# A change to a kernel

A Trainium2 kernel in Tile. Each change is traced through the code before it is run; then its result is given, and at the end why.

## The inputs

From the reference program:

~~~python
D_MODEL = 1024
BATCH = 1
SEQ = 256
DEPTH = 2
GRID_W = 64
CTX_LEN = 256
N_MIXERS = 3
N_LAYERS_A = (DEPTH + 2) // N_MIXERS
N_LAYERS_B = (DEPTH + 1) // N_MIXERS
N_LAYERS_C = DEPTH // N_MIXERS
N_MOD = 6
HEAD_DIM = 64
N_HEADS = D_MODEL // (2 * HEAD_DIM)
V_HEAD_DIM = 2 * HEAD_DIM
Q_BLOCK = 128
ROPE_THETA = 10000.0
D_FF = 4 * D_MODEL
HYENA_EMB_DIM = 33
HYENA_FILTER_ORDER = 64
HYENA_SHORT_WIDTH = 3
HYENA_DECAY_TARGET = 1e-2
HYENA_FAST_DECAY_PCT = 0.3
HYENA_SLOW_DECAY_PCT = 1.5
CONV_WIDTH = 31
NORM_EPS = 1e-6
LN_EPS = 1e-5
DEPTH_2 = 1
MIX = D_MODEL // 2
GM_CHUNK = 128
GM_GROUPS = 4
GM_GW = MIX // GM_GROUPS
CONV_WIDTH_2 = 4
LRU_BLOCKS = 8
LRU_BW = MIX // LRU_BLOCKS
LRU_C = 8.0
N_HEADS_2 = 8
HEAD_DIM_2 = MIX // N_HEADS_2
N_KV = 2
HPG = N_HEADS_2 // N_KV
CMP_LEN = 32
CMP_STRIDE = 16
SLC_LEN = 64
SLC_TOPN = 8
WIN = 512
NSA_Q = N_HEADS_2 * HEAD_DIM_2
NSA_KV = N_KV * HEAD_DIM_2
POOL_WINDOWS = (2, 4, 8, 16)
POOL_GROUPS = len(POOL_WINDOWS)
EPS = 1e-6
def setup_inputs(seed=0):
    out = dict(first_inputs(seed))
    for name, value in second_inputs(seed + 1).items():
        if name != "x":
            out[name + "_2"] = value
    return out
def setup_inputs(seed=0):
    import zlib
    import numpy as np
    out = dict(_drawn_inputs(seed))
    spreads = {}
    factors = {'hy_b_short': 2.827,
     'hy_b_out': 29.431,
     'gm_norm_g_2': 32.541,
     'gm_b_2': 27.744,
     'lru_ba_2': 64.0,
     'lru_bx_2': 51.35,
     'cmp_pe_2': 59.614,
     'pool_scale_2': 22.033,
     'router_b_group_2': 56.104,
     'router_b_expert_2': 42.949,
     'final_norm_g_2': 8.366,
     'attn_subln': 3.244,
     'hy_b_in': 4.776,
     'conv_b_2': 6.045,
     'lru_wa_2': 3.603,
     'norm2_g_2': 8.0}
    for name, (base, spread) in spreads.items():
        noise = np.random.default_rng([zlib.crc32(name.encode()), seed]).standard_normal(out[name].shape)
        drawn = base * np.exp(spread * noise) if base else spread * noise
        out[name] = jnp.asarray(drawn.astype(out[name].dtype))
    for name, factor in factors.items():
        out[name] = (out[name] * factor).astype(out[name].dtype)
    return out
~~~

## The kernel

This version passes the check below. Parts that the changes do not touch are left out, as marked.

~~~python
import math
from contextlib import ExitStack
import numpy as np
import concourse.bass as bass
import concourse.tile as tile
from concourse import mybir
from concourse._compat import with_exitstack
F32 = mybir.dt.float32
F32R = mybir.dt.float32r
BF16 = mybir.dt.bfloat16
I32 = mybir.dt.int32
AF = mybir.ActivationFunctionType
ALU = mybir.AluOpType
AX = mybir.AxisListType
PSUM = bass.MemoryType.PSUM
D = 1024
# ... lines 17 to 22 stand in the diff
    p = np.arange(128)
    t = np.arange(256)
    out = {}
    inv = (10000.0 ** (-np.arange(16, dtype=f64) / 16)).astype(np.float32).astype(f64)
# ... lines 27 to 33 left out
    th = 2 * np.pi / 512 * (k + 0.5)
    fwd = np.outer(t, th)
# ... lines 36 to 39 left out
    out["idft"] = np.concatenate([rows(c.T / 256), rows(s.T / 256)], 1)
# ... lines 41 to 50 left out
    out["cvalid"] = ok.any(1).astype(f64).reshape(2, 128).T
# ... lines 52 to 68 left out
    ww = (np.float32(2.0 * math.pi) * t.astype(np.float32) / np.float32(256)).astype(np.float32)
    f = np.linspace(1e-4, 15, 16, dtype=np.float32)
    fw = (f[:, None] * ww[None, :]).astype(np.float32).astype(f64)
# ... lines 72 to 79 left out
    cols, at = [], {}
    o = 0
    for name, v in out.items():
        v = np.ascontiguousarray(v, dtype=np.float32)
        at[name] = (o, v.shape[1])
        o += v.shape[1]
        cols.append(v)
    return np.ascontiguousarray(np.concatenate(cols, 1)), at
_CONST, _AT = _host_consts()
class Kernel:
    def __init__(self, ctx, tc, a, cst, out, dbg=None):
        self.tc, self.nc, self.a, self.cst, self.out = tc, tc.nc, a, cst, out
        self.dbg = dbg or {}
        P = lambda name, bufs, **kw: ctx.enter_context(tc.tile_pool(name=name, bufs=bufs, **kw))
        self.cp = P("cp", 1)
        self.sp = P("sp", 4)
        self.raw_st = ExitStack()
        self.rawp = self.raw_st.enter_context(self.pool("rawp", 3, side="right"))
        self.hip = P("hip", 5)
        self.lop = P("lop", 5)
        self.acc = P("acc", 2, space=PSUM)
        self.psp = P("psp", 4, space=PSUM)
# ... lines 102 to 107 stand in the diff
        return self.psp.tile([128, 512], F32, name="ps")
    def c_dram(self, name, p=128):
        o, n = _AT[name]
        return self.cst[0:p, o:o + n]
    def const(self, name, p=128, pool=None, eng=None):
        o, n = _AT[name]
        t = (pool or self.cp).tile([128, n], F32, name="c_" + name)
        (eng or self.nc.scalar).dma_start(t[0:p, :], self.cst[0:p, o:o + n])
# ... lines 116 to 123 stand in the diff
            v = v.rearrange("p (a b) -> p a b", a=src.shape[1])
        self.nc.sync.dma_start(v, src)
        return t
    def split(self, hi, lo, src, scale=None):
        nc = self.nc
        if scale is None:
            nc.scalar.activation(hi, src, AF.Copy)
            nc.vector.tensor_sub(lo, src, hi.bitcast(F32))
# ... lines 132 to 139 stand in the diff
        for h in range(2):
            hi = self.hip.tile([128, 1024], F32R, name="whi")
            lo = self.lop.tile([128, 1024], F32R, name="wlo")
            if by == "c":
                v = rv[:, :, h * (b // 2):(h + 1) * (b // 2)]
                n = a
            else:
                v = rv[:, h * (a // 2):(h + 1) * (a // 2), :]
                n = a // 2
            hv, lv = (t.rearrange("p (a b) -> p a b", a=n) for t in (hi, lo))
            self.split(hv, lv, v)
            out.append((hv, lv))
        return out
    def mm3(self, out, lh, ll, rh, rl, start, stop, **kw):
        m = self.nc.tensor.matmul
        m(out, lh, rh, start=start, stop=False, **kw)
        m(out, lh, rl, start=False, stop=False, **kw)
        m(out, ll, rh, start=False, stop=stop, **kw)
    def small(self, n, name, p=128):
        return self.sp.tile([128, n], F32, name=name)
    def rstd(self, ss, n, name, scale=1.0 / D, eps=1e-6):
        r = self.small(n, name + "_r")
        self.nc.gpsimd.tensor_scalar(r, ss, scale, eps, op0=ALU.mult, op1=ALU.add)
        q = self.small(n, name + "_q")
        self.nc.gpsimd.tensor_tensor(q, r, self.mhalf[:, 0:n], op=ALU.pow)
        return q
    def evac(self, out, src):
        self.nc.scalar.activation(out, src, AF.Copy)
# ... lines 168 to 172 left out
    def setup(self):
        nc, a = self.nc, self.a
        cp = self.cp
        r0 = cp.tile([128, 128], F32, name="r0")
        r1 = cp.tile([128, 128], F32, name="r1")
        r2 = cp.tile([128, 128], F32, name="r2")
        for r in (r0, r1, r2):
# ... lines 180 to 184 left out
        self.h = cp.tile([128, 2, D], F32, name="h")
# ... lines 186 to 191 left out
        ident = cp.tile([128, 128], F32, name="ident")
        nc.gpsimd.memset(ident, 1.0)
        nc.gpsimd.affine_select(ident, ident, pattern=[[1, 128]], base=0, channel_multiplier=-1,
                                compare_op=ALU.is_equal, fill=0.0)
        self.ident = ident
        self.ones = cp.tile([128, 128], F32, name="ones")
        nc.vector.memset(self.ones, 1.0)
        self.mhalf = cp.tile([128, 16], F32, name="mhalf")
        nc.vector.memset(self.mhalf, -0.5)
        self.r0, self.r1, self.r2 = r0, r1, r2
        th = cp.tile([16, 128], F32, name="cth")
        nc.scalar.activation(th, r0[0:16, :], AF.Tanh, scale=0.5)
        nc.vector.scalar_tensor_tensor(th, th, 1.0, r0[0:16, :], op0=ALU.add, op1=ALU.mult)
        nc.vector.tensor_scalar(r0[0:16, :], th, 0.5, None, op0=ALU.mult)
        self.k0 = cp.tile([128, 128], F32, name="k0")
        self.k1 = cp.tile([128, 128], F32, name="k1")
        self.k2 = cp.tile([128, 128], F32, name="k2")
        pt = self.ps()
        nc.tensor.transpose(pt[:, 0:128], r0, ident)
        nc.vector.tensor_copy(self.k0, pt[:, 0:128])
    def setup_late(self):
        nc, a = self.nc, self.a
        r1, r2 = self.r1, self.r2
        q = nc.gpsimd
        rw = lambda ap: ap.rearrange("(k p) -> k p", p=128)
        q.dma_start(r1[0:24, :], rw(a["hy_b_in"][0]))
        q.dma_start(r1[24:96, :], a["hy_w_short"][0].rearrange("w (k p) -> (w k) p", p=128))
        q.dma_start(r1[96:120, :], rw(a["hy_b_short"][0]))
        q.dma_start(r2[0:8, :], rw(a["norm1_g_2"][0]))
        q.dma_start(r2[8:24, :], a["conv_w_2"][0].rearrange("w (k p) -> (w k) p", p=128))
        q.dma_start(r2[24:28, :], rw(a["conv_b_2"][0]))
        q.dma_start(r2[28:32, :], rw(a["lru_ba_2"][0]))
# ... lines 224 to 229 stand in the diff
        for r, k in ((r1, self.k1), (r2, self.k2)):
            pt = self.ps()
            nc.tensor.transpose(pt[:, 0:128], r, self.ident)
            nc.vector.tensor_copy(k, pt[:, 0:128])
    def mod_first(self, pool):
        nc, a = self.nc, self.a
        w = a["w_mod"][0].rearrange("(k p) n -> p k n", p=128)
        ps = [self.ps() for _ in range(2)]
        am = [pool.tile([128, D], F32, name=f"am{i}") for i in range(2)]
        for kc in range(8):
            raw = self.raw(w[:, kc, 0:2048])
            for n in range(2):
                nc.tensor.matmul(ps[n][0:2, :], self.k0[:, kc:16:8], raw[:, n * 512:n * 512 + 512],
                                 start=(kc == 0), stop=(kc == 7))
            for i in range(2):
                sc = self.k0[:, 8 * i + kc:8 * i + kc + 1]
                if kc == 0:
                    nc.vector.tensor_scalar(am[i], raw[:, 1024:2048], sc, None, op0=ALU.mult)
                else:
                    nc.vector.scalar_tensor_tensor(am[i], raw[:, 1024:2048], sc, am[i], op0=ALU.mult, op1=ALU.add)
# ... lines 250 to 252 left out
        pt = self.ps()
# ... lines 254 to 257 left out
        for c in range(8):
            nc.tensor.transpose(pt[:, 2 * c:2 * c + 2], m[:, c * 128:c * 128 + 128], self.ident[0:2, 0:2])
        sh, G = [], []
        for i in range(2):
            s = self.cp.tile([128, 8], F32, name=f"sh0_{i}")
            g = self.cp.tile([128, 8], F32, name=f"g0_{i}")
# ... lines 264 to 266 left out
            sh.append(s)
            G.append(g)
        return sh, G
    def mod_gen(self, l, j, gain=None, gate=None):
        nc, a = self.nc, self.a
        acc = self.gp.tile([128, D], F32, name="macc")
        nc.gpsimd.memset(acc, 0.0)
        nc.sync.dma_start(acc[0:1, :], a["b_mod"][l:l + 1, j * D:j * D + D])
        w = a["w_mod"][l].rearrange("(k p) n -> p k n", p=128)
        if gate is not None:
            g = self.gp.tile([128, D], F32, name="gate")
            nc.sync.dma_start(g, self.bcast(l * D, gate, D))
        for k2 in range(4):
            raw = self.raw(w[:, 2 * k2:2 * k2 + 2, j * D:j * D + D])
            for i in range(2):
                k = 2 * k2 + i
                nc.vector.scalar_tensor_tensor(acc, raw[:, i * D:i * D + D], self.k0[:, k:k + 1], acc,
# ... lines 284 to 317 left out
    def side(self, gen):
# ... lines 319 to 330 left out
    def xhat(self, src, x, t):
        nc = self.nc
        ss = self.small(1, "ss")
        nc.scalar.activation(x[:, t], src[:, t], AF.Square, accum_out=ss)
        r = self.rstd(ss, 1, "rs")
        nc.vector.tensor_scalar(x[:, t], src[:, t], r, None, op0=ALU.mult)
# ... lines 337 to 339 left out
    def post(self, acc, t, gate):
# ... lines 341 to 344 left out
        ss = self.small(1, "ssp")
        nc.scalar.activation(junk, y, AF.Square, accum_out=ss)
# ... lines 347 to 349 left out
    def norm_u(self, src, t, G, sh, hi, lo, col=0):
        nc, tr = self.nc, self.tr
        junk = tr.tile([128, D], BF16, name="junk")
        ss = self.small(2, "ss")
# ... lines 354 to 360 left out
        nc.vector.tensor_scalar(dg, self.ident, r, None, op0=ALU.mult)
        cs = slice(col + t * 128, col + t * 128 + 128)
        for q in range(2):
            pt = self.ps()
            for i in range(4):
                kc = 4 * q + i
                nc.tensor.matmul(pt[:, i * 128:i * 128 + 128], src[:, t, kc * 128:kc * 128 + 128], dg, start=True, stop=True)
            for i in range(4):
                kc = 4 * q + i
# ... lines 370 to 383 left out
    def units(self, acc, us, first=False, last=False, tmajor=False):
        order = [(i, t) for t in range(2) for i in range(len(us))] if tmajor else \
            [(i, t) for i in range(len(us)) for t in range(2)]
        for i, t in order:
            hi, lo, wh, wl = us[i]
            ts = slice(t * 128, t * 128 + 128)
            for h in range(2):
                hs = slice(h * 512, h * 512 + 512)
# ... lines 392 to 396 left out
    def proj_t(self, ps, w, hi, lo, cols=slice(0, 256)):
# ... lines 398 to 422 left out
    def diff_attention(self, pool, uhi, ulo):
# ... lines 424 to 434 left out
        lp = pool.tile([128, 2, 64], F32, name="lp", bufs=1)
# ... lines 436 to 438 left out
        nc.vector.tensor_reduce(ls, lp, axis=AX.X, op=ALU.add)
# ... lines 440 to 453 left out
        def project(hp):
# ... lines 455 to 478 left out
            for h in range(2):
                for t in (2, 3, 0, 1):
                    ts = slice(t * 128, t * 128 + 128)
                    for kk in range(4):
                        kc = 4 * h + kk
# ... lines 484 to 489 left out
        def attend(hp, q, k, v, oT):
# ... lines 491 to 530 left out
            ss = self.small(4, "sso")
            on = pool.tile([128, 4, 128], F32, name="on", bufs=1)
# ... lines 533 to 569 left out
    def mlp(self, l, kfp=None):
# ... lines 571 to 573 left out
        with self.pool(f"mlp{l}", 2) as pool:
# ... lines 575 to 585 left out
            hT = {}
            def stage_in(j):
# ... lines 588 to 596 left out
                hi = pool.tile([128, 2, 256], F32R, name="hhi", bufs=3)
                lo = pool.tile([128, 2, 256], F32R, name="hlo", bufs=3)
# ... lines 599 to 618 left out
    def filters(self, pool, kf):
        nc, a, tc = self.nc, self.a, self.tc
        k2 = self.k2
# ... lines 622 to 626 left out
        wo = self.rawp.tile([128, 2048], F32, name="raw")
# ... lines 628 to 654 left out
        draw = self.rawp.tile([128, 2048], F32, name="raw")
# ... lines 656 to 658 left out
        for half in range(2):
# ... lines 660 to 676 left out
            for i, op in ((0, ALU.add), (1, ALU.subtract)):
                x = pool.tile([128, 2, 512], F32, name="fsum")
                nc.vector.tensor_tensor(x, hf, hb, op=op)
                hi = pool.tile([128, 2, 512], F32R, name="fhi")
                lo = pool.tile([128, 2, 512], F32R, name="flo")
# ... lines 682 to 692 left out
    def hyena(self, kf):
# ... lines 694 to 697 left out
        with ExitStack() as st:
# ... lines 699 to 710 left out
            def table(name):
                thi = dp.tile([128, 2, 2, 256], F32R, name=name + "hi")
                tlo = dp.tile([128, 2, 2, 256], F32R, name=name + "lo")
# ... lines 714 to 729 left out
            def vx(half):
                for c2 in range(2):
                    cc = half * 4 + c2 * 2
                    zs = {}
                    for part in (1, 2):
                        ww = self.weight(w[:, :, part * D + cc * 128:part * D + cc * 128 + 256], "c")
# ... lines 736 to 749 left out
            def x0s(c2):
                ww = self.weight(w[:, :, c2 * 256:c2 * 256 + 256], "c")
# ... lines 752 to 755 left out
            def dft(half):
                thi, tlo = tabs["dft"]
                yh, yl = [], []
                cs = slice(half * 512, half * 512 + 512)
                for i in range(2):
                    yh.append(dp.tile([128, 2, 512], F32R, name=f"yh{i}"))
                    yl.append(dp.tile([128, 2, 512], F32R, name=f"yl{i}"))
# ... lines 763 to 778 left out
            def idft(half, y):
                thi, tlo = tabs["idft"]
                yh, yl = y
                res = []
                for c2 in range(2):
# ... lines 784 to 795 left out
                    hi = zp.tile([128, 2, 256], F32R, name="gyh")
                    lo = zp.tile([128, 2, 256], F32R, name="gyl")
                    self.split(hi.rearrange("p a b -> p (a b)"), lo.rearrange("p a b -> p (a b)"), s)
                    res.append((cc, (hi, lo)))
# ... lines 800 to 830 left out
    def hybrid(self):
        nc, a = self.nc, self.a
        k2 = self.k2
# ... lines 834 to 836 left out
        with ExitStack() as st:
            pool = st.enter_context(self.pool("hb"))
            wp = st.enter_context(self.pool("hbw", 2))
# ... lines 840 to 842 left out
            ys = {}
            for b in range(4):
                ys[b] = (pool.tile([128, 4, 256], F32R, name=f"ybh{b}"), pool.tile([128, 4, 256], F32R, name=f"ybl{b}"))
            for t in range(2):
                self.norm_u(self.h, t, k2[:, 0:8], None, uhi, ulo)
# ... lines 848 to 883 stand in the diff
                    nc.scalar.activation(th, ps, AF.Tanh, scale=0.5)
                    if dp % 2 == 0:
                        wbr = self.weight(wb[b][:, :, dp * 256:dp * 256 + 512], "c")
                    pb = self.ps()
                    yh, yl = ys[b]
# ... lines 889 to 895 left out
                    if n == 0:
                        nc.vector.scalar_tensor_tensor(mg[:, dp], th, 1.0, pb, op0=ALU.add, op1=ALU.mult)
                    else:
                        nc.vector.scalar_tensor_tensor(th, th, 1.0, pb, op0=ALU.add, op1=ALU.mult)
                        nc.vector.tensor_add(mg[:, dp], mg[:, dp], th)
                    if n == 3:
                        mh = ep.tile([128, 2, 256], F32R, name=f"mhi{dp}")
                        ml = ep.tile([128, 2, 256], F32R, name=f"mlo{dp}")
                        self.split(mh.rearrange("p a b -> p (a b)"), ml.rearrange("p a b -> p (a b)"), mg[:, dp], scale=0.5)
# ... lines 905 to 912 left out
            for b in range(4):
                self.dump(f"y{b}h", ys[b][0])
                self.dump(f"y{b}l", ys[b][1])
            for t in range(2):
# ... lines 917 to 923 stand in the diff
        ww = self.weight(w[:, :, col:col + 256], "c")
        ps = self.ps()
        for i in range(2):
            self.proj_t(ps[:, i * 256:i * 256 + 256], ww[i], uhi, ulo)
            self.tick()
        return ps
    def gelu2(self, out, ps, wp):
        nc = self.nc
        s = wp.tile([128, 512], F32, name="g0")
        nc.scalar.activation(s, ps, AF.Square)
# ... lines 934 to 936 left out
        nc.vector.scalar_tensor_tensor(out, s, 1.0, ps, op0=ALU.add, op1=ALU.mult)
    def flat_split(self, y, sl, src, scale=None):
        hi, lo = (t[:, sl, :].rearrange("p a b -> p (a b)") for t in y)
        self.split(hi, lo, src, scale)
    def nsa_in(self, pool):
# ... lines 942 to 944 left out
        ps = [self.ps() for _ in range(2)]
        for k4 in range(2):
            raw = self.raw(w[:, 4 * k4:4 * k4 + 4, 2048:2560])
            for h in range(2):
                whi = self.hip.tile([128, 1024], F32R, name="whi")
                wlo = self.lop.tile([128, 1024], F32R, name="wlo")
                for k in range(2):
                    ks = slice(k * 512, k * 512 + 512)
                    rs = slice(h * 1024 + k * 512, h * 1024 + k * 512 + 512)
                    self.split(whi[:, ks].rearrange("p (c g d) -> p g c d", c=4, g=2),
                               wlo[:, ks].rearrange("p (c g d) -> p g c d", c=4, g=2),
                               raw[:, rs].rearrange("p (g c d) -> p g c d", c=4, g=2))
                for c in range(4):
                    dst = ps[c // 2][:, (c % 2) * 256:(c % 2) * 256 + 256]
                    for k in range(2):
                        lh, ll = (x[:, k * 512 + c * 128:k * 512 + c * 128 + 128] for x in (whi, wlo))
                        kc = 4 * k4 + 2 * h + k
                        self.mm3(dst, lh, ll, uhi[:, kc, :], ulo[:, kc, :], start=(kc == 0 and c % 2 == 0),
                                 stop=(kc == 7), skip_group_check=True)
# ... lines 964 to 966 left out
        for i in range(3):
            t = pool.tile([128, 2, 256], F32, name=f"kv{i}")
            ps = self.hproj(2560 + 256 * i)
            self.evac(t.rearrange("p a b -> p (a b)"), ps)
            kv.append(t)
        return qT, kv
    def nsa(self, pool, wp, y, qT, kv):
        nc, a = self.nc, self.a
        w, uhi, ulo = self.hb
        ident = self.ident
# ... lines 977 to 979 left out
        src = a["cmp_pe_2"][0].rearrange("c l d -> (c l) d")
# ... lines 981 to 991 left out
        pt = self.ps()
# ... lines 993 to 997 left out
        for c in range(2):
            w1 = self.rawp.tile([128, 2048], F32, name="raw")
# ... lines 1000 to 1002 left out
            src = kv[0][:, c, :].rearrange("p (n l) -> p n l", l=16)
# ... lines 1004 to 1021 left out
        hs, xs = hid[:, :, 0:15], x[:, :, 0:15]
        nc.scalar.activation(hs, hv, AF.Square)
        nc.vector.tensor_scalar(hs, hs, 0.044715, 1.0, op0=ALU.mult, op1=ALU.add)
        nc.vector.tensor_mul(hs, hs, hv)
        nc.scalar.activation(hs, hs, AF.Tanh, scale=GELU_C)
        nc.vector.scalar_tensor_tensor(hs, hs, 1.0, hv, op0=ALU.add, op1=ALU.mult)
        nc.vector.tensor_scalar(xs, hs, 0.5, None, op0=ALU.mult)
# ... lines 1029 to 1139 left out
        def values(c, g, eT):
# ... lines 1141 to 1148 left out
            hs = slice((j % 2) * 64, (j % 2) * 64 + 64)
# ... lines 1150 to 1175 left out
    def lru(self, pool, wp, y):
        nc, a = self.nc, self.a
        k2 = self.k2
# ... lines 1179 to 1198 left out
        for nm in ("lru_wa_2", "lru_wx_2"):
            t = pool.tile([128, 4, 128], F32, name="bd" + nm[4:6])
            nc.gpsimd.memset(t, 0.0)
            src = a[nm][0].rearrange("(c b) i j -> b i c j", b=2)
# ... lines 1203 to 1209 left out
                wt = pool.tile([128, 2, 256], F32, name="lw")
# ... lines 1211 to 1264 left out
    def gmlp(self, pool, wp, y):
# ... lines 1266 to 1275 left out
        for i in range(2):
            ww = self.weight(w[:, :, 512 + i * 256:768 + i * 256], "k")
            for h in range(2):
                for t in range(2):
                    for kk in range(4):
                        kc = 4 * h + kk
# ... lines 1282 to 1288 left out
        def rest():
            ss = self.small(2, "vss")
# ... lines 1291 to 1294 left out
            pt = self.psp.tile([128, 4, 128], F32, name="ps")
# ... lines 1296 to 1304 left out
            for c2 in range(2):
# ... lines 1306 to 1314 left out
                nc.vector.tensor_add(mx.rearrange("p (g t s) -> p g t s", g=2, t=2), pt.rearrange("p (g t s) -> p g t s", g=2, t=2),
                                     gb[:, 2 * c2:2 * c2 + 2, None, :].to_broadcast([128, 2, 2, 128]))
# ... lines 1317 to 1319 left out
        gen = self.side(rest())
        for c2 in range(2):
# ... lines 1322 to 1324 left out
            ug.append(g)
        return gen
    def pool_mixer(self, pool, wp, y):
        nc, a = self.nc, self.a
        k2 = self.k2
# ... lines 1330 to 1333 left out
        xs = []
        def rest():
            for g in range(4):
                x = xs[g]
                cur = x
                for k in range(g + 1):
                    d = 1 << k
                    nxt = wp.tile([128, Z + 256], F32, name="pls", bufs=3)
                    nc.vector.tensor_add(nxt[:, d:], cur[:, d:], cur[:, 0:Z + 256 - d])
                    if k < g:
                        nc.vector.memset(nxt[:, 0:d], 0.0)
                    cur = nxt
                pl = wp.tile([128, 256], F32, name="plp")
                nc.vector.tensor_mul(pl, cur[:, Z:], icnt[:, g * 256:g * 256 + 256])
                nc.vector.tensor_sub(pl, pl, x[:, Z:])
                yield
                pt = self.ps()
                nc.tensor.matmul(pt[:, 0:256], pw[:, g, :], pl, start=True, stop=True)
                self.split(y[0][:, g, :], y[1][:, g, :], pt[:, 0:256], scale=k2[:, 40 + g:41 + g])
                yield
        for c2 in range(2):
            ps = self.hproj(3352 + c2 * 256)
            for i in range(2):
                x = pool.tile([128, Z + 256], F32, name=f"plx{2 * c2 + i}")
                nc.gpsimd.memset(x[:, 0:Z], 0.0)
# ... lines 1359 to 1369 stand in the diff
        tlo = pool.tile([128, 2, D], F32R, name="tlo")
        tri = self.const("tri_lt", pool=pool)
        iota = self.const("iota", pool=pool)
        fold = self.const("fold", pool=pool)
        first = self.const("first", pool=pool)
        ident = self.ident
        sel = pool.tile([128, 2, 16], F32, name="sel")
        comb = pool.tile([128, 2, 16], F32, name="comb")
        slot = pool.tile([128, 2, 16], F32, name="slot")
        with self.pool("moex") as px:
            gbc = px.tile([128, D], F32, name="gbc")
            nc.scalar.dma_start(gbc, self.bcast(0, a["norm2_g_2"], D))
            wr = px.tile([128, 8, 20], F32, name="wr")
            nc.scalar.dma_start(wr[:, :, 0:4], a["router_w_group_2"][0].rearrange("(k p) n -> p k n", p=128))
            nc.scalar.dma_start(wr[:, :, 4:20], a["router_w_expert_2"][0].rearrange("(k p) n -> p k n", p=128))
# ... lines 1385 to 1412 stand in the diff
            def top(src, nm):
                m, o, q = T("m" + nm), T("o" + nm, 4), T("q" + nm)
                V.tensor_reduce(m, src, axis=AX.X, op=ALU.max)
                V.tensor_tensor(o, src, b4(m), op=ALU.is_equal)
                V.tensor_mul(o, o, fb)
                V.tensor_reduce(q, o, axis=AX.X, op=ALU.max)
                V.tensor_tensor(o, o, b4(q), op=ALU.is_equal)
                return m, o
            gm, go = top(gl, "g")
            ge, gw = T("ge", 4), T("gw")
            V.tensor_sub(ge, gl, b4(gm))
            nc.scalar.activation(ge, ge, AF.Exp)
            V.tensor_reduce(gw, ge, axis=AX.X, op=ALU.add)
            V.reciprocal(gw, gw)
            ig, tm = T("ig", 4), T("tm", 4, 4)
            V.tensor_mul(tm, el.rearrange("p t (g e) -> p t e g", g=4), go[:, :, None, :].to_broadcast([128, 2, 4, 4]))
            V.tensor_reduce(ig, tm, axis=AX.X, op=ALU.add)
            m1, o1 = top(ig, "1")
            i2 = T("i2", 4)
            V.scalar_tensor_tensor(i2, o1, -3e38, ig, op0=ALU.mult, op1=ALU.add)
            m2, o2 = top(i2, "2")
            e2, p1, p2 = T("e2"), T("p1"), T("p2")
            V.tensor_sub(e2, m2, m1)
            nc.scalar.activation(e2, e2, AF.Exp)
            V.tensor_scalar(p1, e2, 1.0, None, op0=ALU.add)
            V.reciprocal(p1, p1)
            V.tensor_mul(p1, p1, gw)
            V.tensor_mul(p2, p1, e2)
            cw, se = T("cw", 4), T("se", 4)
            V.tensor_mul(cw, o1, b4(p1))
            V.tensor_mul(i2, o2, b4(p2))
            V.tensor_add(cw, cw, i2)
            V.tensor_add(se, o1, o2)
            for dst, src in ((comb, cw), (sel, se)):
# ... lines 1447 to 1452 stand in the diff
            nc.tensor.matmul(pn[:, 16:32], self.ones, sel[:, 0], start=False, stop=True)
            nc.tensor.matmul(pn[:, 32:48], self.ones, sel[:, 0], start=True, stop=False)
            nc.tensor.matmul(pn[:, 32:48], self.ones, sel[:, 1], start=False, stop=True)
            sf = slot.rearrange("p t n -> p (t n)")
            V.scalar_tensor_tensor(sf, pn[:, 0:32], 1.0, sel.rearrange("p t n -> p (t n)"), op0=ALU.add, op1=ALU.mult)
            V.tensor_scalar(sf, sf, -1.0, None, op0=ALU.add)
            mxc = T("mxc")[:, 0:1]
            V.tensor_reduce(mxc, pn[:, 32:48], axis=AX.X, op=ALU.max)
            over = pool.tile([128, 1], I32, name="over")
            V.tensor_scalar(over, mxc, 64.5, None, op0=ALU.is_gt)
        self.dump("comb", comb)
# ... lines 1464 to 1478 stand in the diff
        self.moe_down(wp, prev[1], prev[2], prev[0] % 4, prev[3], yacc, False, True)
        for t in range(2):
            hv = self.h[:, t].rearrange("p (a b) -> p a b", a=2)
            nc.vector.tensor_add(hv, hv, yacc[t])
        rv = nc.values_load(over[0:1, 0:1], min_val=0, max_val=1)
        with tc.If(rv > 0):
            with tc.For_i(0, 16, 1) as e:
                yacc = self.new_acc()
                view = lambda n: a[n][0, bass.ds(e, 1)].rearrange("o (k p) n -> p (o k) n", p=128)
                wv = [view(n) for n in ("moe_w_gate_2", "moe_w_up_2", "moe_w_down_2")]
                for off in (64, 128, 192):
                    xs = self.moe_gather(wp, [(slot[:, :, 0:1], comb[:, :, 0:1])], off)
                    hid = self.moe_up(wp, xs, 0, wv)
                    self.moe_down(wp, hid, xs, 0, wv, yacc, off == 64, off == 192)
# ... lines 1493 to 1499 left out
        st.close()
    def moe_gather(self, wp, sc, off):
        nc = self.nc
        thi, tlo, iota, fold, slot, comb = self.moe_t
        n = len(sc)
        P = wp.tile([128, 2, n, 2, 64], F32R, name="P", bufs=1)
        for i, (s, c) in enumerate(sc):
# ... lines 1507 to 1513 left out
        for k2 in range(4):
            pt = self.psp.tile([128, 2, n, 64], F32, name="ps")
            for j in range(2):
                k = 2 * k2 + j
                ks = slice(k * 128, k * 128 + 128)
                m = 0
                for src in (thi, tlo):
                    for t in range(2):
                        nc.tensor.matmul(pt[:, j], src[:, t, ks], P[:, t, :, 0, :], start=(m == 0), stop=(m == 3))
                        m += 1
            for j in range(2):
                k = 2 * k2 + j
                self.split(x[:, :, k, 0, :], x[:, :, k, 1, :], pt[:, j])
        PT, CW = [], []
        for i, (s, c) in enumerate(sc):
            pt = self.ps()
            Pf = [P[:, t, i].bitcast(F32).rearrange("p a b -> p (a b)") for t in range(2)]
            for t in range(2):
                nc.tensor.transpose(pt[:, t * 128:t * 128 + 128], Pf[t], self.ident)
# ... lines 1533 to 1538 left out
            PT.append(pT)
            CW.append(cw)
        return x, PT, CW
    def moe_up(self, wp, xs, i, w):
        nc = self.nc
        fold = self.moe_t[3]
        x = xs[0]
        gs = []
# ... lines 1547 to 1553 stand in the diff
                        lh = x[:, i, k].rearrange("p a b -> p (a b)")
                        nc.tensor.matmul(ps, lh, ww[h][0][:, kk, :], start=(k == 0), stop=False)
                        nc.tensor.matmul(ps, lh, ww[h][1][:, kk, :], start=False, stop=(k == 7))
            g = wp.tile([128, 512], F32, name=f"gu{n}")
            self.evac(g, ps)
            gs.append(g)
        pf = self.psp.tile([128, 2, 4, 64], F32, name="ps")
        for n in range(2):
            for f in range(4):
                nc.tensor.matmul(pf[:, n, f, :], gs[n][:, f * 128:f * 128 + 128], fold, start=True, stop=True)
        th = wp.tile([128, 4, 64], F32, name="th")
# ... lines 1565 to 1585 stand in the diff
            for t in range(2):
                lt = PT[i][:, t * 128:t * 128 + 128]
                nc.tensor.matmul(yacc[t][:, h], lt, yh, start=first, stop=False)
                nc.tensor.matmul(yacc[t][:, h], lt, yl, start=False, stop=last)
    def final(self):
        nc = self.nc
        with self.pool("fin") as px:
            g = px.tile([128, D], F32, name="fg")
            nc.scalar.dma_start(g, self.bcast(0, self.a["final_norm_g_2"], D))
# ... lines 1595 to 1602 stand in the diff
        with self.pool("gp", 2) as gp:
            self.gp = gp
            self.layer0()
            self.setup_late()
            with self.pool("kfp") as kfp:
                kf = self.mlp(0, kfp)
                self.hyena(kf)
# ... lines 1610 to 1615 stand in the diff
    Kernel(ctx, tc, a, cst, out, dbg).build()
_INS = ['x', 'c', 'ctx', 'c_ctx', 'w_mod', 'b_mod', 'norm_mix_pre', 'norm_mix_post', 'norm_mlp_pre', 'norm_mlp_post',
        'w_mlp_in', 'w_mlp_out', 'attn_w_qkv', 'attn_w_out', 'attn_lambda', 'attn_subln', 'hy_w_in', 'hy_b_in',
# ... lines 1619 to 1621 left out
        'cmp_w2_2', 'pool_w_2', 'pool_scale_2', 'w_branch_2', 'w_out_2', 'norm2_g_2', 'router_w_group_2',
        'router_b_group_2', 'router_w_expert_2', 'router_b_expert_2', 'moe_w_gate_2', 'moe_w_up_2', 'moe_w_down_2',
        'final_norm_g_2']
def kernel(**inputs):
# ... lines 1626 to 1635 left out
    out = nc.dram_tensor("out", (1, S, D), F32, kind="ExternalOutput").ap()
# ... lines 1637 to 1640 left out
~~~

## The check

Each version is built for the chip and then run in the instruction-level simulator with its race detector on. The run must end, and the outputs must be finite and agree with the reference within bounds. A version can fail by a data race, a semaphore race, a deadlock, NaN or inf, wrong values, a read of memory that it has not written, or a refusal by the build. The simulator fills memory that was never written with NaN and refuses most reads of bytes that still belong to an earlier tile. Tile gives a tile its slot at its first write; tiles of one tag take their slots in the order in which the code first writes them, while other ready work may be reordered; a deadlock over slots is found when the kernel is built.

## Change 1, to the kernel above

~~~diff
--- before.py
+++ after.py
@@ -17,6 +17,7 @@
 S = 256
 NEG = -1e30
 BG = (1, 1)
+NPRE = 5
 GELU_C = math.sqrt(2.0 / math.pi)
 def _host_consts():
     f64 = np.float64
@@ -102,6 +103,8 @@
         self.mod = {}
         self.bgq = []
         self.sides = []
+        self.pre = None
+        self.fetched = []
     def pool(self, name, bufs=1, side=None):
         return self.tc.tile_pool(name=name, bufs=bufs, reuse_waits="tile", side=side)
     def ps(self, name="ps"):
@@ -116,8 +119,14 @@
         return t
     def bcast(self, ap1d_off, tensor, n):
         return bass.AP(tensor=tensor.tensor, offset=tensor.offset + ap1d_off, ap=[[0, 128], [1, n]])
+    def raw_tile(self):
+        if self.pre is None:
+            return self.rawp.tile([128, 2048], F32, name="raw")
+        self.npre += 1
+        p = self.pre if self.npre % (NPRE + 3) < NPRE else self.rawp
+        return p.tile([128, 2048], F32, name="raw")
     def raw(self, src, b=None):
-        t = self.rawp.tile([128, 2048], F32, name="raw")
+        t = self.raw_tile()
         n = src.shape[1] * (src.shape[2] if len(src.shape) == 3 else 1)
         v = t[:, 0:n]
         if len(src.shape) == 3:
@@ -132,8 +141,8 @@
         else:
             nc.scalar.activation(hi, src, AF.Copy, scale=scale)
             nc.vector.scalar_tensor_tensor(lo, src, scale, hi.bitcast(F32), op0=ALU.mult, op1=ALU.subtract)
-    def weight(self, src, by):
-        raw = self.raw(src)
+    def weight(self, src, by, raw=None):
+        raw = self.raw(src) if raw is None else raw
         a, b = src.shape[1], src.shape[2]
         rv = raw.rearrange("p (a b) -> p a b", a=a)
         out = []
@@ -224,6 +233,7 @@
         q.dma_start(r2[32:36, :], rw(a["lru_bx_2"][0]))
         q.dma_start(r2[36:40, :], rw(a["lru_lambda_2"][0]))
         q.dma_start(r2[40:44, :], rw(a["pool_scale_2"][0]))
+        q.dma_start(r2[48:56, :], rw(a["norm2_g_2"][0]))
         q.dma_start(r2[44:45, 0:64], a["hy_filt_b1"])
         q.dma_start(r2[45:46, 0:64], a["hy_filt_freq"])
         q.dma_start(r2[46:48, 0:64], a["hy_filt_b2"][0])
@@ -848,36 +858,37 @@
             self.tr_st.close()
             self.hb = (w, uhi, ulo)
             s_nsa = ExitStack()
-            np_ = s_nsa.enter_context(self.pool("nsa"))
-            nw = s_nsa.enter_context(self.pool("nsaw", 2))
+            np_ = s_nsa.enter_context(self.pool("nsa", side="right"))
+            nw = s_nsa.enter_context(self.pool("nsaw", 2, side="right"))
             qT, kv = self.nsa_in(np_)
             nsa = self.side(self.nsa(np_, nw, ys[2], qT, kv))
             s_pl = ExitStack()
-            plp = s_pl.enter_context(self.pool("pl", side="right"))
-            plw = s_pl.enter_context(self.pool("plw", 2, side="right"))
+            plp = s_pl.enter_context(self.pool("pl"))
+            plw = s_pl.enter_context(self.pool("plw", 2))
             pl = self.pool_mixer(plp, plw, ys[3])
             s_gm = ExitStack()
             gmp = s_gm.enter_context(self.pool("gm"))
             gm = self.gmlp(gmp, wp, ys[0])
             self.finish(pl)
-            s_pl.close()
-            s_lru = ExitStack()
-            lp = s_lru.enter_context(self.pool("lru", side="right"))
-            lw = s_lru.enter_context(self.pool("lruw", 2, side="right"))
-            lru = self.lru(lp, lw, ys[1])
             self.finish(gm)
             s_gm.close()
+            s_pl.close()
             s_mg = ExitStack()
             mp = s_mg.enter_context(self.pool("mg"))
             mg = mp.tile([128, 4, 512], F32, name="merged")
-            hi = lo = None
+            s_lru = ExitStack()
+            lp = s_lru.enter_context(self.pool("lru"))
+            lw = s_lru.enter_context(self.pool("lruw", 2))
+            lru = self.lru(lp, lw, ys[1])
             for n, b in enumerate((3, 0, 1, 2)):
                 if b == 1:
                     self.finish(lru)
                     s_lru.close()
                 if b == 2:
                     self.finish(nsa)
-                    ep = s_mg.enter_context(self.pool("mge", side="right"))
+                    s_nsa.close()
+                    ep = s_mg.enter_context(self.pool("mge"))
+                    self.moe_prefetch()
                 for dp in range(4):
                     ps = self.hproj(3864 + b * D + dp * 256)
                     th = mp.tile([128, 512], F32, name="mgth", bufs=2)
@@ -917,7 +928,6 @@
                 hv = self.h[:, t].rearrange("p (a b) -> p a b", a=2)
                 nc.vector.tensor_add(hv, hv, acc[t])
             s_mg.close()
-            s_nsa.close()
         self.dump("h4", self.h)
     def hproj(self, col):
         w, uhi, ulo = self.hb
@@ -1359,11 +1369,18 @@
                 nc.scalar.activation(x[:, Z:], ps[:, i * 256:i * 256 + 256], AF.Copy)
                 xs.append(x)
         return self.side(rest())
+    def moe_prefetch(self):
+        self.pre = self.raw_st.enter_context(self.pool("pre", NPRE, side="right"))
+        self.npre = -1
+        w = self.moe_weights(0)
+        srcs = [w[n][:, m * h:m * h + m, :] for n, m in enumerate((4, 4, 2)) for h in range(2)]
+        self.fetched = [self.raw(x) for x in srcs[0:NPRE]]
+    def moe_weights(self, e):
+        a = self.a
+        return [a[n][0, e].rearrange("(k p) n -> p k n", p=128) for n in ("moe_w_gate_2", "moe_w_up_2", "moe_w_down_2")]
     def moe(self):
         nc, a, tc = self.nc, self.a, self.tc
-        self.raw_st.close()
         st = ExitStack()
-        self.rawp = st.enter_context(self.pool("rawm", 5, side="right"))
         pool = st.enter_context(self.pool("moe"))
         wp = st.enter_context(self.pool("moew", 2))
         thi = pool.tile([128, 2, D], F32R, name="thi")
@@ -1385,28 +1402,32 @@
             br = px.tile([128, 20], F32, name="br")
             nc.scalar.dma_start(br[:, 0:4], self.bcast(0, a["router_b_group_2"], 4))
             nc.scalar.dma_start(br[:, 4:20], self.bcast(0, a["router_b_expert_2"], 16))
-            x = px.tile([128, 2, D], F32, name="xh")
-            tT = px.tile([128, 8, 256], F32, name="tT")
-            for t in range(2):
-                self.xhat(self.h, x, t)
-                nc.vector.tensor_mul(x[:, t], x[:, t], gbc)
+            V = nc.vector
+            V.tensor_mul(wr, wr, self.k2[:, 48:56, None].to_broadcast([128, 8, 20]))
+            hT = px.tile([128, 8, 256], F32, name="hT")
+            pr = self.ps()
+            lg = px.tile([128, 2, 20], F32, name="r_lg")
+            rs = []
+            for t in range(2):
+                x = px.tile([128, D], F32, name="xh")
+                ss = self.small(1, "ss")
+                nc.scalar.activation(x, self.h[:, t], AF.Square, accum_out=ss)
+                rs.append(self.rstd(ss, 1, "rs"))
                 for q in range(2):
                     pt = self.ps()
                     for i in range(4):
                         kc = 4 * q + i
-                        nc.tensor.transpose(pt[:, i * 128:i * 128 + 128], x[:, t, kc * 128:kc * 128 + 128], ident)
-                    self.evac(tT[:, 4 * q:4 * q + 4, t * 128:t * 128 + 128], pt.rearrange("p (a b) -> p a b", a=4))
-            pr = self.ps()
-            for t in range(2):
+                        nc.tensor.transpose(pt[:, i * 128:i * 128 + 128], self.h[:, t, kc * 128:kc * 128 + 128], ident)
+                    dst = hT[:, 4 * q:4 * q + 4, t * 128:t * 128 + 128]
+                    if q:
+                        V.tensor_copy(dst, pt.rearrange("p (a b) -> p a b", a=4))
+                    else:
+                        self.evac(dst, pt.rearrange("p (a b) -> p a b", a=4))
                 for kc in range(8):
-                    nc.tensor.matmul(pr[:, t * 20:t * 20 + 20], tT[:, kc, t * 128:t * 128 + 128], wr[:, kc, :],
+                    nc.tensor.matmul(pr[:, t * 20:t * 20 + 20], hT[:, kc, t * 128:t * 128 + 128], wr[:, kc, :],
                                      start=(kc == 0), stop=(kc == 7))
-            for t in range(2):
-                self.split(thi[:, t], tlo[:, t], x[:, t])
+                V.scalar_tensor_tensor(lg[:, t], pr[:, t * 20:t * 20 + 20], rs[t], br, op0=ALU.mult, op1=ALU.add)
             T = lambda n, *s: px.tile([128, 2] + list(s), F32, name="r_" + n)
-            V = nc.vector
-            lg = T("lg", 20)
-            V.tensor_add(lg, pr[:, 0:40].rearrange("p (t n) -> p t n", t=2), br[:, None, :].to_broadcast([128, 2, 20]))
             gl, el = lg[:, :, 0:4], lg[:, :, 4:20]
             b4 = lambda m: m[:, :, None].to_broadcast([128, 2, 4])
             fb = first[:, None, :].to_broadcast([128, 2, 4])
@@ -1447,6 +1468,10 @@
                 for t in range(2):
                     V.tensor_mul(dst[:, t].rearrange("p (g e) -> p g e", g=4), go[:, t, :, None].to_broadcast([128, 4, 4]),
                                  src[:, t, None, :].to_broadcast([128, 4, 4]))
+            for t in range(2):
+                x = px.tile([128, D], F32, name="xh")
+                V.scalar_tensor_tensor(x, self.h[:, t], rs[t], gbc, op0=ALU.mult, op1=ALU.mult)
+                self.split(thi[:, t], tlo[:, t], x)
             pn = self.ps()
             nc.tensor.matmul(pn[:, 0:16], tri, sel[:, 0], start=True, stop=True)
             nc.tensor.matmul(pn[:, 16:32], tri, sel[:, 1], start=True, stop=False)
@@ -1464,15 +1489,11 @@
         self.dump("slot", slot)
         yacc = self.new_acc()
         self.moe_t = (thi, tlo, iota, fold, slot, comb)
-        def wviews(e):
-            return (a["moe_w_gate_2"][0, e].rearrange("(k p) n -> p k n", p=128),
-                    a["moe_w_up_2"][0, e].rearrange("(k p) n -> p k n", p=128),
-                    a["moe_w_down_2"][0, e].rearrange("(k p) n -> p k n", p=128))
         prev = None
         for e in range(16):
             if e % 4 == 0:
                 xs = self.moe_gather(wp, [(slot[:, :, i:i + 1], comb[:, :, i:i + 1]) for i in range(e, e + 4)], 0)
-            cur = (e, self.moe_up(wp, xs, e % 4, wviews(e)), xs, wviews(e))
+            cur = (e, self.moe_up(wp, xs, e % 4, self.moe_weights(e)), xs, self.moe_weights(e))
             if prev is not None:
                 self.moe_down(wp, prev[1], prev[2], prev[0] % 4, prev[3], yacc, prev[0] == 0, False)
             prev = cur
@@ -1547,7 +1568,7 @@
         for n in range(2):
             ps = self.ps()
             for h4 in range(2):
-                ww = self.weight(w[n][:, 4 * h4:4 * h4 + 4, :], "k")
+                ww = self.weight(w[n][:, 4 * h4:4 * h4 + 4, :], "k", self.fetched.pop(0) if self.fetched else None)
                 for h in range(2):
                     for kk in range(2):
                         k = 4 * h4 + 2 * h + kk
@@ -1565,21 +1586,24 @@
         nc.scalar.activation(th, pf[:, 0], AF.Tanh, scale=0.5)
         nc.vector.scalar_tensor_tensor(th, th, 1.0, pf[:, 0], op0=ALU.add, op1=ALU.mult)
         nc.vector.tensor_mul(th, th, pf[:, 1])
-        hT = wp.tile([128, 4, 2, 64], F32R, name="hT")
-        self.split(hT[:, :, 0, :], hT[:, :, 1, :], th)
+        hT = wp.tile([128, 2, 2, 64], F32R, name="hT")
+        self.split(hT[:, :, 0, :], hT[:, :, 1, :], th[:, 0:2])
         return hT, th
     def moe_down(self, wp, hid, xs, i, w, yacc, first, last):
         nc = self.nc
         hT, th = hid
         x, PT, CW = xs
-        wd = [x for h in range(2) for x in self.weight(w[2][:, 2 * h:2 * h + 2, :], "k")]
+        wd = self.weight(w[2][:, 0:2, :], "k")
+        raw = (self.fetched.pop(0) if self.fetched else self.raw(w[2][:, 2:4, :])).rearrange("p (a b) -> p a b", a=2)
         for h in range(2):
             hs = slice(h * 512, h * 512 + 512)
             ps = self.ps()
-            for k in range(4):
+            for k in range(2):
                 lh = hT[:, k].rearrange("p a b -> p (a b)")
                 nc.tensor.matmul(ps, lh, wd[k][0][:, 0, hs], start=(k == 0), stop=False)
-                nc.tensor.matmul(ps, lh, wd[k][1][:, 0, hs], start=False, stop=(k == 3))
+                nc.tensor.matmul(ps, lh, wd[k][1][:, 0, hs], start=False, stop=(k == 1))
+            for k in range(2, 4):
+                nc.tensor.matmul(ps[0:64, :], th[:, k], raw[:, k - 2, hs], start=False, stop=(k == 3), skip_group_check=True)
             yh = wp.tile([128, 512], F32R, name="yeh")
             yl = wp.tile([128, 512], F32R, name="yel")
             self.split(yh, yl, ps, scale=CW[i])
@@ -1595,8 +1619,10 @@
             x = px.tile([128, 2, D], F32, name="xh")
             o = self.out[0].rearrange("(t p) d -> p t d", p=128)
             for t in range(2):
-                self.xhat(self.h, x, t)
-                nc.vector.tensor_mul(x[:, t], x[:, t], g)
+                ss = self.small(1, "ss")
+                nc.scalar.activation(x[:, t], self.h[:, t], AF.Square, accum_out=ss)
+                r = self.rstd(ss, 1, "rs")
+                nc.vector.scalar_tensor_tensor(x[:, t], self.h[:, t], r, g, op0=ALU.mult, op1=ALU.mult)
                 nc.sync.dma_start(o[:, t], x[:, t])
     def build(self):
         self.setup()
@@ -1610,6 +1636,7 @@
             self.mlp(1)
         self.hybrid()
         self.moe()
+        self.raw_st.close()
         self.final()
 @with_exitstack
 def tile_kernel(ctx, tc, a, cst, out, dbg=None):
~~~

### Trace

1. Hunks in order.
   - `NPRE = 5`, plus `self.pre` and `self.fetched`.
   - `raw_tile` chooses between the pool `pre` (5 slots of tag "raw", 8 KiB each) and `rawp` (3 slots); `raw` now calls it.
   - `weight` takes an optional `raw`.
   - `setup_late` puts `norm2_g_2` into r2 rows 48:56, which become k2 columns 48:56.
   - `hybrid`: nsa pools move to the right side; pl and lru pools to the left; close order changes; `moe_prefetch` is called at b == 2.
   - `moe_prefetch` and `moe_weights` are new, and `rawm` goes.
   - Router: h is transposed without normalisation, gain is folded into `wr`, rstd is applied to the logits; x and its split come later.
   - `wviews` becomes `moe_weights`.
   - `moe_up` pops `fetched`; hT shrinks to two k-chunks.
   - `moe_down` runs chunks 2 and 3 in fp32 into ps rows 0:64.
   - `final` fuses the two products; `raw_st` closes after `moe`.

2. r2 rows 48:56: the printed loads end at `r2[46:48, 0:64]`, so nothing printed overlaps them. The transpose of r2 into k2 follows in the same function, and every k2 read comes after it. `rw` gives row k = gain of channels k*128..k*128+127, so k2[p, 48+k] is the gain of channel k*128+p, matching `wr` in "(k p) n -> p k n". `self.k2[:, 48:56, None]` broadcasts to [128,8,20]. Closes.

3. Pool nesting. Left: pl, plw, gm open; gm closes, then pl; then mg, then lru; lru closes at b == 1; mge opens over mg at b == 2. Right: rawp, nsa, nsaw; `s_nsa.close()` precedes `moe_prefetch`, which opens `pre` over rawp. Both sides are last-in first-out. `raw_st.close()` after `self.moe()` drops pre, then rawp. Closes for order. Space: the pool sizes of moe are partly in left-out lines, so the total cannot be formed; it remains open.

4. Router algebra: logits = rstd * (h · (g*w)) + b, applied by `V.scalar_tensor_tensor(lg[:, t], pr[...], rs[t], br, ...)`. That has one PSUM tensor input, and rs[t] is a [128,1] scalar. The sp pool has 4 buffers; tags "ss", "rs_r" and "rs_q" have two uses each here, and rs[0], rs[1] are still held when x is formed. No third "rs_q" is printed between. pr opens group t=0 in columns 0:20, finishes it, then t=1 starts in 20:40. The second start clears written-bits but not data, and the first group is complete. Closes.

5. fp32 tail of `moe_down`: hT[:, k] is 128 columns (hi 64, lo 64), so ps rows 0:64 carry hi and 64:128 carry lo. Chunks 0 and 1 write all rows; then `nc.tensor.matmul(ps[0:64, :], th[:, k], raw[:, k - 2, hs], start=False, ...)` adds the full-precision product. The Trainium skill's PSUM page says a matmul without first_mm accumulates where the bit is set, and that last_mm has no effect on the bits. Rows 0:64 are set by the k=0 start. th is [128,4,64] with two buffers and is read one expert later: expert e's th is read after expert e+1's th is written, two live tiles, which fits. Closes.

6. Slots of `pre`. `self.npre = -1`, and each `raw_tile` call does `self.npre += 1`. The five prefetches get npre 0..4, all below NPRE, so they take all five `pre` slots. They are kept in `self.fetched` for readers in `moe_up`. Question: does any other raw call reach `pre` before those readers release it?

7. After the prefetch, at b == 2, the loop `for dp in range(4)` runs. Each trip calls `self.hproj(...)`, which does `self.weight(w[:, :, col:col + 256], "c")` with no raw argument, hence one raw. Each even dp also does `wbr = self.weight(wb[b]...)`, one more. Count:
   - dp 0 hproj: npre 5, 5 % 8 = 5, rawp.
   - dp 0 wbr: npre 6, rawp.
   - dp 0 `unit2` (left-out lines): npre 7, rawp.
   - dp 1 hproj: npre 8, 8 % 8 = 0 < 5, `pre`.

   The sixth tile of tag "raw" in `pre` therefore needs the slot of fetched[0]. Any further raw taken by a background tick would only bring this earlier.

8. Who frees fetched[0]? Its only printed reader is the split inside `weight(..., self.fetched.pop(0) ...)` in `moe_up` of expert 0. That stands after the whole merge and the router in code. Could the scheduler move that split ahead? It writes tags "whi" and "wlo" of hip and lop. Tiles of one tag are first written in code order, so the "whi" of dp 1's hproj must be first written before moe_up's "whi". The dp 1 write reads the raw tile that waits for the slot. The cycle is: raw of dp 1 waits for release of fetched[0]; the release waits for moe_up's split; the split's whi waits behind dp 1's whi; dp 1's whi waits for its raw DMA. No schedule breaks it.

9. A second route to the same end: moe_up's matmuls, which free its whi tiles, need xs from `moe_gather`, which needs the router and `self.h`, which the merge updates. So even apart from tag order, only the first splits could run early, within hip's five buffers. The tag order already forbids that.

10. Pop order, separately. fetched is gate0, gate1, up0, up1, down0 of expert 0. `moe_up` for e = 0 pops four. The loop calls `moe_up` for e = 1 before `moe_down` of e = 0 (`if prev is not None`), so the first pop at e = 1 hands down0 of expert 0 to the first gate half of expert 1. Also, `moe_down` would pop for rows `2:4`, whereas the fifth prefetch is `0:2`. That would give wrong values wherever expert 1 has tokens, but only in a kernel that ran.

11. `final`: x[:, t] first receives the squares, then is overwritten by h * r * g; both are on tracked tiles. Closes.

12. Ranking. The slot cycle at dp 1 of the last merge branch is certain on every schedule and is found while the kernel is built, before any value exists. The swapped weight of step 10 is masked by it. The unformed space total is the only competitor for an earlier stop. The forecast is a deadlock over the slots of `pre`.

Verdict before the run: it deadlocks (chance of passing: 2 in 100).

### Result

The version deadlocked.

~~~text
DeadlockException: Deadlock detected!
Tile raw_10651 (needed by I-10652, InstDMACopy from kernel.py::134) is waiting for a slot of tag 'raw' (without tag= or offset=, a tile's tag is its name) of pool 'pre' (bufs=5); all of that tag's slots are held by raw_10503, raw_10505, raw_10507, raw_10509, raw_10511.
Tile raw_11551 (needed by I-11552, InstDMACopy from kernel.py::134) is waiting for a slot of tag 'raw' (without tag= or offset=, a tile's tag is its name) of pool 'rawp' (bufs=3); all of that tag's slots are held by raw_10889, raw_10981, raw_11415.
If the tiles on a line above must be live at the same time, raise bufs= for their tag or give some of them another tag.
  line 1664, in kernel: with tile.TileContext(nc) as tc:
~~~

## Trying a fix

Steps 7 and 8 found this: raw_10651 is the sixth tile of 'pre', and raw_10503 to raw_10511 are the five prefetches. raw_11551 in 'rawp' is likely downstream. Other raws must stay in `rawp` while `fetched` is non-empty; step 10's wrong pop order is mended too.

~~~diff
--- before.py
+++ after.py
@@ -121,5 +121,5 @@
         return bass.AP(tensor=tensor.tensor, offset=tensor.offset + ap1d_off, ap=[[0, 128], [1, n]])
     def raw_tile(self):
-        if self.pre is None:
+        if self.pre is None or self.fetched:
             return self.rawp.tile([128, 2048], F32, name="raw")
         self.npre += 1
@@ -1373,6 +1373,6 @@
         self.pre = self.raw_st.enter_context(self.pool("pre", NPRE, side="right"))
         self.npre = -1
-        w = self.moe_weights(0)
-        srcs = [w[n][:, m * h:m * h + m, :] for n, m in enumerate((4, 4, 2)) for h in range(2)]
+        ws = [self.moe_weights(e) for e in range(2)]
+        srcs = [w[n][:, m:m + 4, :] for w in ws for n in range(2) for m in (0, 4)]
         self.fetched = [self.raw(x) for x in srcs[0:NPRE]]
     def moe_weights(self, e):
@@ -1595,5 +1595,5 @@
         x, PT, CW = xs
         wd = self.weight(w[2][:, 0:2, :], "k")
-        raw = (self.fetched.pop(0) if self.fetched else self.raw(w[2][:, 2:4, :])).rearrange("p (a b) -> p a b", a=2)
+        raw = self.raw(w[2][:, 2:4, :]).rearrange("p (a b) -> p a b", a=2)
         for h in range(2):
             hs = slice(h * 512, h * 512 + 512)
~~~

Every raw of the merge now goes to `rawp`, as before the change, until `moe_up` has popped all five. The fifth prefetch becomes expert 1's first gate half, which is what the fifth pop uses. The next `pre` request follows those readers in code, so no cycle remains. No tile is added. The risks are a space total that rests on left-out lines, and the untried router and fp32 tail, whose traces close. Chance of passing: 83 in 100.

The patched version passed the check.

The run confirms that the build orders all slots and the outputs agree; it was not run on a chip. The patch cures the fault. While `fetched` is non-empty, loads share the three `rawp` slots, and expert 0's down half is no longer prefetched. No run tested the three hunks separately.

## Why change 1 failed

The deciding rule, that tiles of one tag are first written in code order, is given with the check; the message confirms the wait for slots, not the "whi" link. Before the change, the printed loads in `weight` were split right after they were drawn, so none of those tiles had its reader behind a later draw of its tag. The first `moe_up` reader stands behind the merge's "whi" writes.

On a chip. The build stops while the instructions are being ordered, so no program exists and nothing reaches a chip.

The trace in hindsight. Steps 7 and 8 decided it: the count reaching 8 in the merge, and the "whi" order that holds back the release.

Step 10 has one false clause, "`moe_down` would pop for rows `2:4`". `moe_up` takes four entries at expert 0 and the fifth at expert 1, so the list is empty when `moe_down` first runs and `self.raw` is called. The rest of step 10 holds: down rows 0:2 would have served as expert 1's first gate half. That error was never run; the patched version lacks it, since its fifth source is that gate half.

Step 7 rests partly on left-out merge lines. Step 9 is no second route to the deadlock. It grants that the first splits could run early without the tag order, and such a split is what releases fetched[0]; the matmuls it names release the "whi" tiles, not the raw tile. Step 3's open space total stopped neither build: the patched version passed with the pools and their buffer counts unchanged.

To carry over. When a change holds prefetched tiles in a rotating pool, count every draw from that pool between the prefetch and its first reader, and where the draws exceed the free slots, check whether the reader waits, through its data or through tags written in code order, behind one of those draws.
